# A change to a kernel

A Trainium2 kernel in Tile. Each change is traced through the code before it is run; then its result is given, and at the end why.

## The inputs

From the reference program:

~~~python
D_MODEL = 1024
BATCH = 1
SEQ = 512
DEPTH = 1
GRID_W = 64
CTX_LEN = 256
HEAD_DIM = 64
N_HEADS = 16
N_KV_HEADS = 4
GROUP = N_HEADS // N_KV_HEADS
ATTN_W = N_HEADS * HEAD_DIM
KV_W = N_KV_HEADS * HEAD_DIM
WINDOW = 128
ATTN_BLOCK = 128
ATTN_SCALE = HEAD_DIM ** -0.5
ROPE_BASE = 10000.0
ROPE_PAIRS = HEAD_DIM // 4
POOL_WINDOWS = (2, 4, 8, 16)
N_POOL_GROUPS = len(POOL_WINDOWS)
POOL_W = D_MODEL
POOL_GROUP_W = POOL_W // N_POOL_GROUPS
IN_W = ATTN_W + 2 * KV_W + POOL_W + 2 * D_MODEL
SPLIT_POINTS = (ATTN_W, ATTN_W + KV_W, ATTN_W + 2 * KV_W,
                ATTN_W + 2 * KV_W + POOL_W, ATTN_W + 2 * KV_W + POOL_W + D_MODEL)
N_EXPERTS = 32
TOP_K = 4
D_FF = D_MODEL
SWIGLU_ALPHA = 1.702
SWIGLU_LIMIT = 7.0
EXPERT_BLOCK = 128
NORM_EPS = 1e-5
NEG_INF = -1e30
kernel_name = 'hybrid_dit_gqa_pool_moe_block'
_drawn_inputs = setup_inputs
def setup_inputs(seed: int = 0) -> dict:
    key = jax.random.key(seed)
    ks = jax.random.split(key, 24)
    def nrm(k, shape, scale):
        return jax.random.normal(k, shape, jnp.float32) * scale
    D = D_MODEL
    return {
        'x': nrm(ks[0], (BATCH, SEQ, D), 1.0),
        'c': nrm(ks[1], (BATCH, D), 1.0),
        'ctx': nrm(ks[2], (BATCH, CTX_LEN, D), 1.0),
        'c_ctx': nrm(ks[3], (D,), 1.0),
        'w_ada': nrm(ks[4], (DEPTH, D, 6 * D), 0.5 * D ** -0.5),
        'b_ada': nrm(ks[5], (DEPTH, 6 * D), 0.02),
        'norm1_g': 1.0 + nrm(ks[6], (DEPTH, D), 0.02),
        'norm2_g': 1.0 + nrm(ks[7], (DEPTH, D), 0.02),
        'w_in': nrm(ks[8], (DEPTH, D, IN_W), D ** -0.5),
        'b_in': nrm(ks[9], (DEPTH, IN_W), 0.02),
        'attn_sink': nrm(ks[10], (DEPTH, N_HEADS), 0.5),
        'w_pool': nrm(ks[11], (DEPTH, N_POOL_GROUPS, POOL_GROUP_W, POOL_GROUP_W), POOL_GROUP_W ** -0.5),
        'pool_scale': 1.0 + nrm(ks[12], (DEPTH, POOL_W), 0.02),
        'w_attn_br': nrm(ks[13], (DEPTH, ATTN_W, D), ATTN_W ** -0.5),
        'w_pool_br': nrm(ks[14], (DEPTH, POOL_W, D), POOL_W ** -0.5),
        'w_out': nrm(ks[15], (DEPTH, D, D), D ** -0.5),
        'w_router': nrm(ks[16], (DEPTH, D, N_EXPERTS), D ** -0.5),
        'b_router': nrm(ks[17], (DEPTH, N_EXPERTS), 0.01),
        'w_gu': nrm(ks[18], (DEPTH, N_EXPERTS, D, 2 * D_FF), D ** -0.5),
        'b_gu': nrm(ks[19], (DEPTH, N_EXPERTS, 2 * D_FF), 0.02),
        'w_down': nrm(ks[20], (DEPTH, N_EXPERTS, D_FF, D), D_FF ** -0.5),
        'b_down': nrm(ks[21], (DEPTH, N_EXPERTS, D), 0.02),
        'final_g': 1.0 + nrm(ks[22], (D,), 0.02),
    }
def setup_inputs(seed=0):
    import zlib
    import numpy as np
    out = dict(_drawn_inputs(seed))
    spreads = {}
    factors = {'ctx': 3.335,
     'norm1_g': 8.0,
     'norm2_g': 19.682,
     'b_in': 6.552,
     'attn_sink': 8.0,
     'pool_scale': 7.963,
     'b_router': 48.84,
     'b_gu': 42.091,
     'b_down': 64.0,
     'final_g': 8.326}
    for name, (base, spread) in spreads.items():
        noise = np.random.default_rng([zlib.crc32(name.encode()), seed]).standard_normal(out[name].shape)
        drawn = base * np.exp(spread * noise) if base else spread * noise
        out[name] = __import__('jax').numpy.asarray(drawn.astype(out[name].dtype))
    for name, factor in factors.items():
        out[name] = (out[name] * factor).astype(out[name].dtype)
    return out
~~~

## The kernel

This version passes the check below. Parts that the changes do not touch are left out, as marked.

~~~python
from functools import partial
from contextlib import ExitStack
import numpy as np
import concourse.bass as bass
import concourse.tile as tile
from concourse import mybir
from concourse._compat import with_exitstack
F32 = mybir.dt.float32
F32R = mybir.dt.float32r
BF = mybir.dt.bfloat16
I32 = mybir.dt.int32
U32 = mybir.dt.uint32
# ... lines 13 to 15 left out
P = 128
D = 1024
L = 512
LC = 256
KT = D // P
NT = L // P
NTC = LC // P
HD = 64
NKV = 4
# ... lines 25 to 27 left out
NE = 32
TOPK = 4
CAP = 96
NBL = -(-L // CAP) - 1
MAXB = L * TOPK // CAP
LIMIT = 7.0
ALPHA = 1.702
# ... lines 35 to 38 left out
OQ, OK, OV, OU, OGA, OGP = 0, 1024, 1280, 1536, 2560, 3584
R_C, R_CC, R_N1, R_PS, R_BIN, R_BADA, R_END = 0, 8, 16, 24, 32, 68, 108
def shape_constants():
    pos = np.arange(L)
# ... lines 43 to 54 left out
    for g, w in enumerate(POOL_W):
        lo = np.clip(pos - w // 2, 0, L)
        hi = np.clip(pos + w // 2, 0, L)
# ... lines 58 to 60 left out
def body(ctx, tc, x, c, cx, c_ctx, w_ada, b_ada, norm1_g, norm2_g, w_in, b_in, attn_sink, w_pool,
# ... lines 62 to 70 left out
    w_gu, b_gu, w_down, b_down = w_gu[0], b_gu[0], w_down[0], b_down[0]
    out = out[0]
    cp = ctx.enter_context(tc.tile_pool(name="cp", bufs=1))
    sp = ctx.enter_context(tc.tile_pool(name="sp", bufs=1))
    wk = ctx.enter_context(tc.tile_pool(name="wk", bufs=1))
    ps = ctx.enter_context(tc.tile_pool(name="ps", bufs=1, space=bass.MemoryType.PSUM))
    dp = ctx.enter_context(tc.tile_pool(name="dp", bufs=1, space=bass.MemoryType.DRAM))
    def slot(i, shape, dt, name):
        return sp.tile(shape, dt, tag=f"s{i}", name=name)
    wac = {"i": 0}
    def wa(shape, dt, name, i=None):
        if i is None:
            i = wac["i"] % 2
            wac["i"] += 1
        return wk.tile(shape, dt, tag=f"wa{i}", bufs=1, name=name)
    def wb(shape, dt, name):
        return wk.tile(shape, dt, tag="wb", bufs=5, name=name)
    def small(shape, dt, name, bufs=4):
        return wk.tile(shape, dt, tag=f"sm_{name}", bufs=bufs, name=name)
    def ps_s(name):
        return ps.tile([P, 1024], F32, tag="S", bufs=2, name=name)
# ... lines 92 to 97 left out
    def split(hi, lo, raw, eng="act"):
# ... lines 99 to 105 left out
    def mm3(o, lh, ll, rh, rl, n, last=True, first=True):
# ... lines 107 to 113 left out
    ident = cp.tile([P, P], F32, name="ident")
    dve.tensor_scalar(ident, jp, 0.0, None, op0=ALU.is_equal)
# ... lines 116 to 135 left out
        raw = slot(RD[ring["r"] % len(RD)], [P, KT, 256], F32, name)
# ... lines 137 to 139 left out
    def hw(shape, dt, name):
        return wk.tile(shape, dt, tag="hw", bufs=4, name=name)
    def halves(raw, m, eng="act"):
        hi = hw([P, KT, P], F32R, "whi")
        lo = hw([P, KT, P], F32R, "wlo")
# ... lines 145 to 160 left out
    bv = wk.tile([1, 256], F32, tag="tv", bufs=1, name="bv")
# ... lines 162 to 167 left out
        act.activation(t, pt, AF.Identity, bias=bcol(off, m), scale=1.0)
# ... lines 169 to 183 left out
    def x_load(i):
        src = x if i < 2 else cx
        r0 = i * 256 if i < 2 else 0
        nc.sync.dma_start(xt[i], src[r0:r0 + 256].rearrange("(t p) n -> p t n", p=P))
    def wada_load(j):
        for part in (1, 0):
            i = (13, 14, 15, "wa", "wa")[(2 * j + 1 - part) % 5]
            raw = wa([P, KT, 256], F32, "wada") if i == "wa" else slot(i, [P, KT, 256], F32, "wada")
            c0 = part * D + j * 256
# ... lines 193 to 203 left out
        raw = wad.pop((j, 1))
# ... lines 205 to 341 left out
    def k_mm(m):
        wh, wl = kw[m]
# ... lines 344 to 378 left out
    def ada_load(q, s_):
        c0 = 2 * D + q * 256
        raw = slot(s_, [P, KT, 256], F32, "wada2")
# ... lines 382 to 394 left out
    def ada_out(q, raw):
        part, cc = divmod(q, 4)
# ... lines 397 to 462 left out
    def b_out1(U):
        U["tv"] = wk.tile([64, L], F32, tag="tv", bufs=1, name="tv")
# ... lines 465 to 483 left out
    post, lazy, due, cnt = [], [], [], [0]
# ... lines 485 to 560 left out
    tiles, srcs = [], []
# ... lines 562 to 566 left out
    for g in range(NKV):
        if g + 1 < NKV:
            c0 = OQ + (g + 1) * 256
            add_pair(w_in[:, c0:c0 + 256], [q_epi(g + 1, m) for m in range(2)])
        for _ in range(2):
            c0 = (OGA, OGP)[gi // KT] + (gi % KT) * P
# ... lines 573 to 578 left out
    def s_split(i, part):
# ... lines 580 to 585 left out
        hi, lo = wsp[i]
        src = raws[r][:, k, m * P:(m + 1) * P]
# ... lines 588 to 594 left out
    def stream():
        for i, (r, m, epi) in enumerate(tiles):
            while wdone.get(i, 0) < 2:
                run_lazy(1)
            hi, lo = wsp.pop(i)
# ... lines 600 to 623 left out
    at = [None] * NKV
    with tc.manual_schedule():
# ... lines 626 to 650 left out
        st = stream()
# ... lines 652 to 654 left out
        for u in range(NU + 2):
            Bp, Bu, A = Bu, A, (unit(u) if u < NU else None)
            g, n = divmod(u, 4)
            if u < NU and n == 0:
                if g + 1 < NKV:
                    qs_[g + 1] = slot(18 + (g + 1) % 2, [P, GRP, L], F32R, "qs")
            for k in range(SL):
                run_post()
                if Bu and Bu["n"] == 0 and k == 3:
                    at[Bu["g"]] = slot(4 + Bu["g"], [P, 2, 2, L], F32R, f"at{Bu['g']}")
                if A and k < GRP:
                    A["S", k] = ps_s("S")
                    att_scores(A["S", k], qs_[g], A["g"], A["n"], k, A["lo"], A["nl"])
# ... lines 668 to 674 left out
                q = ada_at.get(u - 1)
                if k == 5 and q is not None:
# ... lines 677 to 683 left out
                if A and 1 <= k <= GRP:
                    a_exp(A, k - 1, A.pop(("S", k - 1)))
# ... lines 686 to 695 left out
                for d in [d for d in due if d[0] <= cnt[0]]:
                    lazy.append(d[1])
                    due.remove(d)
                if k == 5 and q is not None:
# ... lines 700 to 702 left out
                if k == 0 and q is not None:
                    for kk in ADN[k]:
                        ada_mul_d(araw[q], kk)
                q = ada_at.get(u)
                if k and q is not None:
                    if k == 3:
                        ada_mul_p(araw[q])
                    for kk in ADN[k]:
                        ada_mul_d(araw[q], kk)
                wsum += FPW[k] * UW.get(u, 1.0)
# ... lines 713 to 724 left out
        lazy.extend(f for _, f in due)
        run_lazy(99)
    qs = qs_[3]
    if "kk" in dbg:
        for v in range(2):
            nc.sync.dma_start(dbg["kk"][v, :, :, 0:L], kkx[v].bitcast(F32))
            nc.sync.dma_start(dbg["kk"][v, :, :, L:], kkc[:, v].bitcast(F32))
# ... lines 732 to 734 left out
    if "at" in dbg:
        for g in range(NKV):
            nc.sync.dma_start(dbg["at"][g], at[g].bitcast(F32))
        return
    def bc_row(ap1d, n):
        return bass.AP(tensor=ap1d.tensor, offset=ap1d.offset, ap=[[0, P], [1, n]])
    inv = [slot(("17a", "17b")[i], [P, 2, L], F32, "inv") for i in range(2)]
    for i in range(2):
        nc.sync.dma_start(inv[i].rearrange("p g l -> p (g l)"),
                          bass.AP(tensor=cinv_t.tensor, offset=cinv_t.offset + 2 * i * L, ap=[[0, P], [1, 2 * L]]))
    po = [None] * 4
    mix = []
    def mix_g(g, df, wph, wpl):
        pg = slot(13 + g, [P, 2, 2, L], F32R, f"po{g}")
        po[g] = pg
        for m in range(2):
            ms = slice(m * P, (m + 1) * P)
# ... lines 752 to 755 left out
            act.activation(pg[:, 0, m, :], pt, AF.Copy, bias=0.0, scale=sc)
            dve.scalar_tensor_tensor(pg[:, 1, m, :], pt, sc, pg[:, 0, m, :].bitcast(F32),
                                     op0=ALU.mult, op1=ALU.subtract)
    for g, w in list(enumerate(POOL_W))[::-1]:
        raw = load_w(w_in[:, OU + g * 256:OU + (g + 1) * 256], "wu_")
        wpr = wk.tile([P, 2, 256], F32, tag="pl", bufs=3, name="wpr")
        nc.sync.dma_start(wpr, w_pool[g].rearrange("(k p) n -> p k n", p=P))
        wph = wk.tile([P, 2, 256], F32R, tag="ph", bufs=3, name="wph")
        wpl = wk.tile([P, 2, 256], F32R, tag="pl", bufs=3, name="wpl")
        split(wph, wpl, wpr)
        df = slot(18 + g % 2, [P, 2, 2, L], F32R, "diff")
        for m in range(2):
            wh, wl = halves(raw, m)
            pt = ps_any("ups")
            mm3(pt, wh, wl, hxa(0), hxa(1), KT)
            buf = wa([P, 3, L + 2 * PAD], F32, "ubuf")
# ... lines 772 to 774 left out
            act.activation(up[:, PAD:PAD + L], pt, AF.Identity, bias=bcol(OU, 2 * g + m), scale=1.0)
# ... lines 776 to 788 left out
        if mix:
            mix.pop()()
# ... lines 791 to 793 left out
    rowb = [wa([P, 2, D], F32, f"rowb{i}") for i in range(2)]
    g1b, s2b, t2b = rowb[0][:, 0], rowb[0][:, 1], rowb[1][:, 0]
    mg0 = [slot(("17a", "17b")[v], [P, 2, L], F32R, f"mg0{v}") for v in range(2)]
    mg = [slot(18 + i, [P, 2, 2, L], F32R, f"mg{i}") for i in range(2)]
    mgx = [[wk.tile([P, L], F32R, tag=("ph", "pl")[v], bufs=3, name="mgx") for m in range(2)]
# ... lines 799 to 803 left out
    ga_t = [slot(i, [P, 4, L], F32, f"gatedA{i}") for i in range(2)]
    def br_load(c8):
        wbr, cc = (w_attn_br, w_pool_br)[c8 // 4], c8 % 4
        return load_w(wbr[:, cc * 256:(cc + 1) * 256], "wbr_")
    def br_gate(mm):
        sg_ = wb([P, L], F32, "sg")
# ... lines 810 to 818 left out
    def wo_load(i):
        src = w_out[:, i * 256:(i + 1) * 256]
        if i > 1:
            return load_w(src, "wo")
        raw = slot(2 + i, [P, KT, 256], F32, "wo")
        nc.sync.dma_start(raw, src.rearrange("(k p) n -> p k n", p=P))
        return raw
    def wo_split(i, j):
        if j == 0:
            wsh[i] = slot((4, 6, 2, 0)[i], [P, KT, 256], F32R, f"woh{i}")
            ws[i] = slot((5, 7, 3, 1)[i], [P, KT, 256], F32R, f"wol{i}")
        k = slice(4 * j, 4 * j + 4)
        split(wsh[i][:, k], ws[i][:, k], wor[i][:, k])
    raw, braw, sgs = None, br_load(0), br_gate(0)
    adas = {NADA: ada_load(NADA, 2), NADA + 1: ada_load(NADA + 1, 3)}
    for dst, part in ((g1b, 2), (t2b, 3)):
        nc.sync.dma_start(dst, bc_row(adad[part - 2], D))
    for i in range(2 * KT):
# ... lines 837 to 843 left out
        act.activation(sg_, sg_, AF.Sigmoid)
        wh, wl = halves(raw, i % 2)
        pt = ps_any("brps")
        src = at if i < KT else po
        mm3(pt, wh, wl, hsel(src, 0), hsel(src, 1), KT)
        (fin_a if i < KT else fin_p)(i % KT, pt, sg_)
        if i == 1:
            mix.pop()()
        if i == 4:
            nc.sync.dma_start(s2b, bc_row(adad[2], D))
# ... lines 854 to 863 left out
        if q < 16:
# ... lines 865 to 867 left out
            else:
                ada_out(q, adas.pop(q))
# ... lines 870 to 880 left out
    h2d = dp.tile([L, D], F32, name="h2d")
    acc = dp.tile([L, D], F32, name="acc")
    for j in range(2):
        wo_split(3, j)
    n2row = hw([P, D], F32, "n2row")
# ... lines 886 to 889 left out
    dve.tensor_scalar(s2b, s2b, 1.0, None, op0=ALU.add)
    nc.sync.dma_start(n2row, bc_row(norm2_g[0], D))
    dve.tensor_mul(s2b, s2b, n2row)
    iota32 = cp.tile([P, NE], F32, name="iota32")
    pool.iota(iota32, pattern=[[1, NE]], base=0, channel_multiplier=0, allow_small_or_imprecise_dtypes=True)
    iota128 = cp.tile([P, P], F32, name="iota128")
    pool.iota(iota128, pattern=[[1, P]], base=1, channel_multiplier=0, allow_small_or_imprecise_dtypes=True)
    pcol = cp.tile([NE, 1], F32, name="pcol")
    pool.iota(pcol, pattern=[[0, 1]], base=0, channel_multiplier=1, allow_small_or_imprecise_dtypes=True)
    tokc = cp.tile([P, NT], F32, name="tokc")
    pool.iota(tokc, pattern=[[P, NT]], base=-int(BIG), channel_multiplier=1,
# ... lines 901 to 907 left out
    Mb = cp.tile([P, NT, NE], BF, name="Mb")
    G = cp.tile([P, NT, NE], F32, name="G")
    rank1 = cp.tile([P, NT, NE], F32, name="rank1")
    ss4 = cp.tile([P, NT, 4], F32, name="ss4")
    ss2 = cp.tile([P, NT], F32, name="ss2")
    rs2 = cp.tile([P, NT], F32, name="rs2")
    X1, H2, TK = [None] * NT, [None] * NT, [None] * NT
    ht = slot(16, [P, 2, KT, P], F32, "h2T")
    def w_load(t):
        xh = slot(13 + t % 3, [P, 2, D], F32, "xh")
        X1[t], H2[t] = xh[:, 0], xh[:, 1]
        nc.sync.dma_start(X1[t], x[t * P:(t + 1) * P])
    def n2_s(t, i):
        cs = slice(i * 256, (i + 1) * 256)
        dve.tensor_mul(H2[t][:, cs], X1[t][:, cs], s2b[:, cs])
    def w_out_q(t, i, late=False):
        ts, cs = slice(t * P, (t + 1) * P), slice(i * 256, (i + 1) * 256)
# ... lines 925 to 930 left out
        jk = wb([P, 256], F32, "jk")
# ... lines 932 to 937 left out
    def n2_h(t):
        h2 = H2[t]
        for i in range(2):
            cs = slice(i * L, (i + 1) * L)
            dve.scalar_tensor_tensor(h2[:, cs], h2[:, cs], rs2[:, t:t + 1], t2b[:, cs], op0=ALU.mult,
                                     op1=ALU.add)
# ... lines 944 to 947 left out
    def h2tr(t):
        h2, hv = H2[t], ht[:, t % 2]
        for i in range(2):
            pt = ps_s("h2ps")[:, 0:L]
            for k in range(4):
                pe.transpose(pt[:, k * P:(k + 1) * P], h2[:, (4 * i + k) * P:(4 * i + k + 1) * P], ident)
            act.copy(hv[:, 4 * i:4 * i + 4, :].rearrange("p k t -> p (k t)"), pt)
    def lgt(t):
# ... lines 956 to 959 left out
        lt_ = wk.tile([NE, P], F32, tag="ot", bufs=1, name="lgT")
        act.activation(lt_, pl_[0:NE, 0:P], AF.Identity, bias=br, scale=1.0)
        TK[t] = pl_, lt_
    def lgt_t(t):
        pl_, lt_ = TK[t]
        pe.transpose(pl_[:, P:P + NE], lt_, ident[0:NE, 0:NE])
# ... lines 966 to 969 left out
    def topk(*ts):
# ... lines 971 to 973 left out
        for k, t in enumerate(ts):
# ... lines 975 to 977 left out
        dve.tensor_scalar(nv, v8[:, :, 0], -1.0, None, op0=ALU.mult)
        ex = small([P, 2, TOPK], F32, "ex", 2)[:, 0:n]
        sm = small([P, 2], F32, "sm", 2)[:, 0:n]
        for k in range(n):
            act.activation(ex[:, k], v8[:, k, 0:TOPK], AF.Exp, bias=nv[:, k:k + 1], scale=1.0,
                           accum_out=sm[:, k:k + 1])
        oh4 = wb([P, 2, TOPK, NE], F32, "oh4")[:, 0:n]
        for k in range(n):
            dve.tensor_tensor(oh4[:, k], iota32[:, None, :].to_broadcast([P, TOPK, NE]),
                              i8[:, k, 0:TOPK, None].to_broadcast([P, TOPK, NE]), op=ALU.is_equal)
# ... lines 988 to 991 left out
    def tab_rank(t, eng):
        oh4 = TK[t][5][:, 0]
        bt = tab["b", t] = wb([P, TOPK, 3, NE], F32R, "tabB")
        dve.tensor_scalar(bt[:, :, 0, :], oh4, tokc[:, t:t + 1], None, op0=ALU.mult)
        rj = small([P, TOPK], F32, "rj", 2)
        tmp = wb([P, TOPK, NE], F32, "tabR")
        dve.tensor_mul(tmp, oh4, rank1[:, t, None, :].to_broadcast([P, TOPK, NE]))
        dve.reduce_sum(rj, tmp, axis=AX.X)
        at_ = tab["a", t] = wb([P, TOPK, CAP], F32R, "tabA")
        for j in range(TOPK):
            eng.tensor_scalar(at_[:, j, :], iota128[:, 0:CAP], rj[:, j:j + 1], None, op0=ALU.is_equal)
    def gates(t):
        a, b, n, sm, ex, oh4 = TK[t]
        dve.reciprocal(sm, sm)
        dve.tensor_mul(ex, ex, sm[:, :, None].to_broadcast([P, n, TOPK]))
        dve.tensor_mul(oh4, oh4, ex[:, :, :, None].to_broadcast([P, n, TOPK, NE]))
# ... lines 1008 to 1013 left out
    def tab_mm(t):
# ... lines 1015 to 1017 left out
        for j in range(TOPK):
            pe.matmul(tab["ps"][0:CAP, 0:3 * NE], tab["a", t][:, j, :],
                      tab["b", t][:, j].rearrange("p c e -> p (c e)"),
                      start=t == 0 and j == 0, stop=t == NT - 1 and j == TOPK - 1)
    def tab_out():
        o = tab["ps"][0:CAP, 0:3 * NE].rearrange("p (c e) -> p c e", c=3)
        dve.tensor_scalar(igs[0:CAP], o[:, 0, :], BIG, None, op0=ALU.add)
    def tab_gt():
        o = tab["ps"][0:CAP, 0:3 * NE].rearrange("p (c e) -> p c e", c=3)
        dve.reduce_sum(gts[0:CAP], o[:, 1:3, :].rearrange("p c e -> p e c"), axis=AX.X)
        dve.tensor_scalar(ltok[0:CAP], o[:, 0, NE - 1:NE], BIG, None, op0=ALU.add)
    def rnk(t):
        pr = ps_any("rkps")
        for tt in range(t):
# ... lines 1032 to 1055 stand in the diff
    g2r = hw([P, D], F32, "g2r")
    nc.sync.dma_start(g2r, bc_row(adad[3], D))
    ltok = cp.tile([P, 1], F32, name="ltok")
    def gather(ig):
        xg = xgb[mr["x"] % 2][0:CAP]
        mr["x"] += 1
        pool.indirect_dma_start(out=xg, out_offset=None, in_=h2d,
                                in_offset=bass.IndirectOffsetOnAxis(ap=ig, axis=0),
                                bounds_check=L - 1, oob_is_err=False)
        return xg
    def dyn_gather(dr, dc):
        oh = wk.tile([P, NT, CAP], F32R, tag="ph", bufs=3, name="oh")
        for t in range(NT):
            pool.tensor_scalar(oh[:, t, :], iota128[:, 0:CAP], dr[:, t:t + 1], None, op0=ALU.is_equal)
        sl = ps_b("PT", "slps")
        for t in range(NT):
            pe.matmul(sl[0:CAP, 0:4], oh[:, t, :], dc[:, t, :], start=t == 0, stop=t == NT - 1)
        ig = small([P, 1], I32, "ig")[0:CAP]
        dve.tensor_scalar(ig, sl[0:CAP, 0:1], BIG, None, op0=ALU.add)
        gt = small([P, 1], F32, "gt")[0:CAP]
        dve.reduce_sum(gt, sl[0:CAP, 2:4], axis=AX.X)
        return gather(ig), ig, gt
    def trans_split(src, hi, lo):
        pt = ps_b("PT", "trps")
        for k in range(4):
            pe.transpose(pt[:, k * CAP:(k + 1) * CAP], src[:, k * P:(k + 1) * P], ident[0:CAP, 0:CAP])
        split(hi, lo, pt[:, 0:4 * CAP].rearrange("p (k s) -> p k s", k=4))
    def prep_x(xg, i, xT):
        ks = slice(4 * i, 4 * i + 4)
# ... lines 1085 to 1099 stand in the diff
                                compute_op=ALU.add)
    bdn = []
    idt = cp.tile([P, NT], I32, name="idt")
    pool.iota(idt, pattern=[[P, NT]], base=0, channel_multiplier=1)
    abt = {}
    def f_gT():
        for i in range(2):
            bdn.append(wk.tile([NE, L], F32, tag="pl", bufs=3, name="bdn"))
            nc.sync.dma_start(bdn[i], b_down[:, i * L:(i + 1) * L])
        abt["gT"] = wk.tile([NE, L], F32, tag="pl", bufs=3, name="gT")
        pt = ps_b("PT", "gTps")
        for t in range(NT):
            pe.transpose(pt[0:NE, t * P:(t + 1) * P], G[:, t, :], ident)
        act.copy(abt["gT"], pt[0:NE, :])
    def f_abm(t, i):
        pt = ps_b("PT", "abps")
        pe.matmul(pt, abt["gT"][:, t * P:(t + 1) * P], bdn[i], start=True, stop=True)
        abt["ps"] = pt
    def f_abv(t, i):
        if i == 0:
            abt["y"] = hw([P, D], F32, "y")
# ... lines 1121 to 1180 stand in the diff
        cs = slice(n * L, (n + 1) * L)
        dve.scalar_tensor_tensor(st["y"][:, cs], st["dn"][n], st["gt"], g2r[0:CAP, cs], op0=ALU.mult,
                                 op1=ALU.mult)
        if st is ST[-1]:
            act.copy(fin["y"][0:CAP, 0, cs], st["y"][:, cs])
            if n == 0:
                fin_lo(st, 0)
        elif n == 1:
# ... lines 1189 to 1200 stand in the diff
    def fin_lo(st, n):
        cs = slice(n * L, (n + 1) * L)
        dve.tensor_sub(fin["y"][0:CAP, 1, cs], st["y"][:, cs], fin["y"][0:CAP, 0, cs].bitcast(F32))
    def fin_add(i, t):
        cs = slice(i * L, (i + 1) * L)
        pt = ps_s("fin")[:, 0:L] if t % 2 else ps_b("PT", "fin")
        xt_ = fin["x"][t]
        for v in range(2):
            pe.matmul(pt, fin["o"][0:CAP, t * P:(t + 1) * P], fin["y"][0:CAP, v, cs], start=v == 0, stop=v == 1)
        dve.tensor_add(xt_[:, 0, cs], xt_[:, 0, cs], pt)
        act.activation(fin["j"][:, cs], xt_[:, 0, cs], AF.Square, accum_out=ss3[:, t, i:i + 1])
        if t == 3:
            pool.tensor_mul(xt_[:, 1, cs], xt_[:, 0, cs], fin["g"][:, cs])
    def fin_out():
        xs, ssum = fin["x"], small([P, NT], F32, "fsum", 2)
        dve.reduce_sum(ssum, ss3, axis=AX.X)
        rsqrt(rs3, ssum, NT, "fin")
        for t in (0, 3, 1, 2):
            if t == 3:
                act.activation(xs[t][:, 1], xs[t][:, 1], AF.Copy, scale=rs3[:, t:t + 1])
            else:
                dve.scalar_tensor_tensor(xs[t][:, 1], xs[t][:, 0], rs3[:, t:t + 1], fin["g"], op0=ALU.mult,
                                         op1=ALU.mult)
            nc.sync.dma_start(out[t * P:(t + 1) * P], xs[t][:, 1])
    def fin_rest(first):
        for t in range(2):
            fin_add(0, t)
        if first:
            fin_lo(ST[-1], 1)
# ... lines 1230 to 1234 left out
    ss3 = cp.tile([P, NT, 2], F32, name="ss3")
    rs3 = cp.tile([P, NT], F32, name="rs3")
    def fin_oh():
        it = wk.tile([P, L], F32, tag="pl", bufs=3, name="iota512")
        pool.iota(it, pattern=[[1, L]], base=0, channel_multiplier=0, allow_small_or_imprecise_dtypes=True)
        fin["o"] = wk.tile([P, L], F32R, tag="pl", bufs=3, name="ohT")
        dve.tensor_scalar(fin["o"][0:CAP], it[0:CAP], ltok[0:CAP], None, op0=ALU.is_equal)
    def f_gather(e):
        st = ST[e]
        st["iscat"], st["gt"] = igs[0:CAP, e:e + 1], gts[0:CAP, e:e + 1]
        st["xg"] = gather(st["iscat"])
    def f_x(st, i):
        if i == 0:
            st["xT"] = new_xT()
        prep_x(st["xg"], i, st["xT"])
# ... lines 1250 to 1252 left out
    def f_cm():
        lt["p"] = ps_b("PT", "cnt")
        for t in range(NT):
            pe.matmul(lt["p"][0:NE, 0:1], Mb[:, t, :], onesb[:, 0:1], start=t == 0, stop=t == NT - 1)
    def f_cv():
        lw = lt["lw"] = wk.tile([NE, P], F32, tag="ot", bufs=1, name="lw")
        cnt, nb, fl = lw[:, 0:1], lw[:, 1:2], lw[:, 3:3 + NBL]
        dve.tensor_copy(cnt, lt["p"][0:NE, 0:1])
        dve.tensor_scalar(fl, iota32[0:NE, 1:NBL + 1], float(CAP), None, op0=ALU.mult)
# ... lines 1262 to 1265 left out
    def f_sm():
# ... lines 1267 to 1269 left out
    def f_sv():
# ... lines 1271 to 1277 left out
        dve.scalar_tensor_tensor(oh_, d_, 0.0, oh_, op0=ALU.is_ge, op1=ALU.mult)
        dve.tensor_scalar(lw[:, 64:64 + MAXB], oh_, pcol, None, op0=ALU.mult)
        dve.tensor_scalar(d_, d_, 1.0, float(CAP), op0=ALU.add, op1=ALU.mult)
        dve.tensor_mul(lw[:, 64 + MAXB:64 + 2 * MAXB], d_, oh_)
    def f_lm():
        lt["p"] = ps_b("PT", "lst2")
        pe.matmul(lt["p"][:, 0:2 * MAXB], onesf[0:NE, :], lt["lw"][:, 64:64 + 2 * MAXB], start=True, stop=True)
    def f_lv():
        dve.tensor_copy(lst.rearrange("p a b -> p (a b)"), lt["p"][:, 0:2 * MAXB])
# ... lines 1287 to 1361 stand in the diff
        for t in range(3):
            w_load(t)
        for c in range(2):
            do_load(c)
        for q, (t, i) in enumerate(units):
            w_out_q(t, i, q >= 14)
            if q in (3, 7):
                n2_r(t)
# ... lines 1370 to 1374 left out
            if q == 7:
                lgt(0)
                w_load(3)
            if q == 8:
                lgt_t(0)
                topk(0)
            if q == 9:
                h2tr(1)
                do_load(2)
                do_load(3)
            if q == 10:
                rnk(0)
                tab_rank(0, pool)
                gates(0)
                gates_g(0)
            if q == 11:
                lgt(1)
                do_load(4)
                do_hi(0)
                do_lo(0, pool)
            if q == 12:
                lgt_t(1)
                topk(1)
            if q == 13:
                rnk(1)
                n2_r(2)
                tab_rank(1, pool)
                gates(1)
                gates_g(1)
            if q == 14:
                n2_h(2)
                do_load(5)
                do_load(6)
        acc_out(2)
        h2_out(2)
        h2tr(2)
        n2_r(3)
        n2_s(3, 2)
        n2_s(3, 3)
        n2_h(3)
        h2_out(3)
        bg_load()
        do_load(7)
        do_load(8)
        do_hi(1)
        do_lo(1, pool)
        tab_mm(0)
        tab_mm(1)
        lgt(2)
        h2tr(3)
        lgt_t(2)
        topk(2)
        lgt(3)
        rnk(2)
        tab_rank(2, pool)
        gates(2)
        lgt_t(3)
        topk(3)
        do_hi(2)
        rnk(3)
        tab_mm(2)
        tab_rank(3, dve)
        gates(3)
        tab_mm(3)
        tab_out()
        f_gather(0)
        f_gather(1)
        do_load(9)
        acc_out(3)
        bg_hi()
        tab_gt()
        do_lo(2)
        gates_g(2)
        gates_g(3)
        for i in range(2):
# ... lines 1450 to 1478 stand in the diff
            nc.sync.dma_start(brow, b_gu[bass.ds(e, 1), :])
            dr = wb([P, NT], F32, "dr")
            thr = wb([P, 1], F32, "thr")
            dve.tensor_copy(thr, lst[:, 1, bass.ds(it, 1)])
            dve.tensor_copy(dr, rank1.rearrange("p t e -> p e t")[:, bass.ds(e, 1), :])
            dve.tensor_scalar(dr, dr, thr, None, op0=ALU.subtract)
            dg = wb([P, NT], F32, "dg")
            dve.tensor_copy(dg, G.rearrange("p t e -> p e t")[:, bass.ds(e, 1), :])
            dc = wb([P, NT, 4], F32R, "dc")
            dve.tensor_copy(dc[:, :, 0], tokc)
            dve.tensor_scalar(dc[:, :, 1], tokc, 0.0, None, op0=ALU.mult)
            dve.tensor_copy(dc[:, :, 2], dg)
            dve.tensor_sub(dc[:, :, 3], dg, dc[:, :, 2].bitcast(F32))
            def dbias(o, c0):
                pe.matmul(o, ones1[:, 0:CAP], brow[:, c0:c0 + L], start=False, stop=True)
            xg, iscat, gt = dyn_gather(dr, dc)
            xT = new_xT()
# ... lines 1496 to 1509 stand in the diff
        'w_pool', 'pool_scale', 'w_attn_br', 'w_pool_br', 'w_out', 'w_router', 'b_router', 'w_gu', 'b_gu',
        'w_down', 'b_down', 'final_g']
_OUTS = [((1, L, D), 'float32')]
def kernel(**inputs):
    import concourse.bacc as bacc
    from concourse.bass_utils import run_bass_kernel_spmd
    nc = bacc.Bacc("TRN2", target_bir_lowering=False, num_devices=1)
# ... lines 1517 to 1519 left out
    for name, a in named:
        arrays[f"in_{name}_dram"] = a
        args.append(nc.dram_tensor(f"in_{name}_dram", a.shape, mybir.dt.from_np(a.dtype),
                                   kind="ExternalInput").ap())
    for i, (shape, dtype) in enumerate(_OUTS):
        dt = mybir.dt.from_np(np.dtype(dtype))
        args.append(nc.dram_tensor(f"out_{i}_dram", shape, dt, kind="ExternalOutput").ap())
# ... lines 1527 to 1530 left out
~~~

## The check

Each version is built for the chip and then run in the instruction-level simulator with its race detector on. The run must end, and the outputs must be finite and agree with the reference within bounds. A version can fail by a data race, a semaphore race, a deadlock, NaN or inf, wrong values, a read of memory that it has not written, or a refusal by the build. The simulator fills memory that was never written with NaN and refuses most reads of bytes that still belong to an earlier tile. Tile gives a tile its slot at its first write; tiles of one tag take their slots in the order in which the code first writes them, while other ready work may be reordered; a deadlock over slots is found when the kernel is built.

## Change 1, to the kernel above

~~~diff
--- before.py
+++ after.py
@@ -1032,24 +1032,26 @@
             pe.matmul(pr[:, 0:NE], onesb, Mb[:, tt, :], start=tt == 0, stop=False)
         pe.matmul(pr[:, 0:NE], lstr, Mb[:, t, :], start=t == 0, stop=True)
         dve.scalar_tensor_tensor(rank1[:, t, :], pr[:, 0:NE], 1.0, Mb[:, t, :], op0=ALU.add, op1=ALU.mult)
-    RS, HS, LS = (9, "wa1", 4, 10, 5, 6, 3, 2), (7, 0, 1, 18), (14, 19, 16, 13)
-    R0 = (9, 10, 4, 5, 6, 3, 2)
-    mr = {"r": 0, "h": 0, "x": 0}
+    RS, HS, LS = (9, 10, 4, 5, 6, 3, 2, "wa1"), (7, 0, 1, 18), (14, 19, 16)
+    mr = {"r": 0, "h": 0, "l": 0, "x": 0}
     def mload(src):
-        r = mr["r"]
-        i = R0[r] if r < len(R0) else RS[(r - len(R0)) % len(RS)]
-        raw = wa([P, 4, L], F32, "mw", 1) if i == "wa1" else slot(i, [P, 4, L], F32, "mw")
+        i = RS[mr["r"] % len(RS)]
         mr["r"] += 1
+        raw = wa([P, 2, D], F32, "mw", 1) if i == "wa1" else slot(i, [P, 2, D], F32, "mw")
         nc.sync.dma_start(raw, src)
         return raw
+    def hi_tile():
+        mr["h"] += 1
+        return slot(HS[(mr["h"] - 1) % len(HS)], [P, 2, D], F32R, "mwh")
+    def lo_tile():
+        mr["l"] += 1
+        return slot(LS[(mr["l"] - 1) % len(LS)], [P, 2, D], F32R, "mwl")
     def msplit(raw):
-        hi = slot(HS[mr["h"] % len(HS)], [P, 4, L], F32R, "mwh")
-        lo = slot(LS[mr["h"] % len(LS)], [P, 4, L], F32R, "mwl")
-        mr["h"] += 1
+        hi, lo = hi_tile(), lo_tile()
         split(hi, lo, raw)
         return hi, lo
-    selm = cp.tile([2 * NE, NE], F32R, name="selm")
-    dve.tensor_add(selm, ident[0:2 * NE, 0:NE], ident[0:2 * NE, NE:2 * NE])
+    selm = cp.tile([P, NE], F32R, name="selm")
+    dve.tensor_add(selm, ident[:, 0:NE], ident[:, NE:2 * NE])
     xgb = [hw([P, D], F32, f"xgb{i}") for i in range(2)]
     for i in range(2):
         pool.memset(xgb[i][0:CAP], 0.0)
@@ -1085,15 +1087,17 @@
         trans_split(xg[:, i * L:(i + 1) * L], xT[:, 0, ks, :], xT[:, 1, ks, :])
     def new_xT():
         return wa([P, 2, KT, CAP], F32R, "xT", 0)
-    def new_aT(j):
-        return slot(("17a", "17b")[j], [P, 2, 4, CAP], F32R, f"aT{j}")
-    def mm_chunk(o, lhs, kh, w, first, last):
+    def mm_chunk(os_, lhs, w, first, last, by_half=False):
         wh, wl = w
-        for k in range(4):
-            kk = 4 * kh + k
-            for a, b in ((0, wh), (1, wh), (0, wl)):
-                pe.matmul(o, lhs(a, kk), b[:, k, :], start=first and k == 0 and a == 0 and b is wh,
-                          stop=last and k == 3 and b is wl)
+        seq = [(k, a, b, j) for a, b in ((0, wh), (1, wh), (0, wl)) for k in range(2) for j in range(2)]
+        if by_half:
+            seq = sorted(seq, key=lambda x: x[3])
+        seen, left = set(), [x[3] for x in seq]
+        for k, a, b, j in seq:
+            left.remove(j)
+            pe.matmul(os_[j], lhs(a, k), b[:, k, j * L:(j + 1) * L], start=first and j not in seen,
+                      stop=last and j not in left)
+            seen.add(j)
     def scatter(y, iscat):
         pool.indirect_dma_start(out=acc, out_offset=bass.IndirectOffsetOnAxis(ap=iscat, axis=0),
                                 in_=y, in_offset=None, bounds_check=L - 1, oob_is_err=False,
@@ -1121,60 +1125,64 @@
         dve.tensor_mul(abt["y"][:, i * L:(i + 1) * L], abt["ps"], g2r[:, i * L:(i + 1) * L])
         if i:
             scatter(abt["y"], idt[:, t:t + 1])
-    def chunk_src(e, kind, j, kh):
-        if kind == "d":
-            src, c0 = w_down, j * L
-        else:
-            src, c0 = w_gu, (D if kind == "l" else 0) + j * L
-        rows = slice(kh * 512, (kh + 1) * 512)
+    def chunk_src(e, kind, kk):
+        src, c0 = (w_down, 0) if kind == "d" else (w_gu, D if kind == "l" else 0)
+        rows = slice(kk * 256, (kk + 1) * 256)
         if isinstance(e, int):
-            return src[e, rows, c0:c0 + L].rearrange("(k p) n -> p k n", p=P)
-        return src[bass.ds(e, 1), rows, c0:c0 + L].rearrange("o (k p) n -> p (o k) n", p=P)
+            return src[e, rows, c0:c0 + D].rearrange("(k p) n -> p k n", p=P)
+        return src[bass.ds(e, 1), rows, c0:c0 + D].rearrange("o (k p) n -> p (o k) n", p=P)
     bg = {}
     def bg_load():
-        bg["r"] = slot(18, [2 * NE, 2 * D], F32, "bgr")
+        bg["r"] = slot(18, [P, 2 * D], F32, "bgr")
+        pool.memset(bg["r"][2 * NE:], 0.0)
         for i in range(2):
             nc.sync.dma_start(bg["r"][i * NE:(i + 1) * NE, :], b_gu)
     def bg_hi():
-        bg["h"] = slot(15, [2 * NE, 2 * D], F32R, "bgh")
+        bg["h"] = slot(15, [P, 2 * D], F32R, "bgh")
         act.copy(bg["h"], bg["r"])
     def bg_lo():
         hl = slice(NE, 2 * NE)
         dve.tensor_sub(bg["h"][hl], bg["r"][hl], bg["h"][hl].bitcast(F32))
     def sbias(e):
         def f(o, c0):
-            pe.matmul(o, selm[:, e:e + 1].to_broadcast([2 * NE, CAP]), bg["h"][:, c0:c0 + L], start=False,
+            pe.matmul(o, selm[:, e:e + 1].to_broadcast([P, CAP]), bg["h"][:, c0:c0 + L], start=False,
                       stop=True)
         return f
-    def chunk_mm(st, kind, j, kh, w):
+    def chunk_mm(st, kind, kk, w):
+        first, last = kk == 0, kk == 3
         if kind == "d":
-            if kh == 0 and j == 0:
+            if first:
                 st["dn"] = [ps_b(("PV", "PJ")[q], "dn")[0:CAP] for q in range(2)]
-            mm_chunk(st["dn"][j], lambda a, kk: st["aT"][kh][:, a, kk - 4 * kh, :], kh, w, kh == 0, kh == 1)
+            mm_chunk(st["dn"], lambda a, k: st["aT"][kk // 2][:, a, kk % 2 * 2 + k, :], w, first, last,
+                     last and st is ST[-1])
             return
-        if kh == 0:
-            st[kind] = ps_s("gu")[0:CAP, 0:L]
-        mm_chunk(st[kind], lambda a, kk: st["xT"][:, a, kk, :], kh, w, kh == 0, False)
-        if kh == 1:
-            st["bias"](st[kind], (D if kind == "l" else 0) + j * L)
+        if first:
+            st[kind] = ps_s("gu")[0:CAP, :]
+        halves_ = [st[kind][:, j * L:(j + 1) * L] for j in range(2)]
+        mm_chunk(halves_, lambda a, k: st["xT"][:, a, 2 * kk + k, :], w, first, False)
+        if last:
+            for j in range(2):
+                st["bias"](halves_[j], (D if kind == "l" else 0) + j * L)
     def f_gm(st):
-        st["gm"] = wb([P, L], F32, "gm")[0:CAP]
+        gs = slot(13, [P, 2, D], F32, "gs")
+        st["gm"], st["sl"] = gs[0:CAP, 0], gs[0:CAP, 1]
         dve.tensor_scalar(st["gm"], st["g"], LIMIT, None, op0=ALU.min)
     def f_sgm(st):
-        st["sgm"] = wb([P, L], F32, "sgm")[0:CAP]
-        act.activation(st["sgm"], st["gm"], AF.Sigmoid, scale=ALPHA)
+        act.activation(st["sl"], st["gm"], AF.Sigmoid, scale=ALPHA)
     def f_gs(st):
-        dve.tensor_mul(st["gm"], st["gm"], st["sgm"])
+        dve.tensor_mul(st["gm"], st["gm"], st["sl"])
     def f_av(st):
-        ln = wb([P, L], F32, "ln")[0:CAP]
-        dve.tensor_scalar(ln, st["l"], LIMIT, -LIMIT, op0=ALU.min, op1=ALU.max)
-        st["av"] = wk.tile([P, L], F32, tag="tv", bufs=1, name="av")[0:CAP]
-        dve.scalar_tensor_tensor(st["av"], ln, 1.0, st["gm"], op0=ALU.add, op1=ALU.mult)
+        dve.tensor_scalar(st["sl"], st["l"], LIMIT, -LIMIT, op0=ALU.min, op1=ALU.max)
+        dve.scalar_tensor_tensor(st["gm"], st["sl"], 1.0, st["gm"], op0=ALU.add, op1=ALU.mult)
     def f_aT(st, j):
         if j == 0:
-            st["aT"] = [None, None]
-        st["aT"][j] = new_aT(j)
-        trans_split(st["av"], st["aT"][j][:, 0], st["aT"][j][:, 1])
+            if st is ST[-1]:
+                both = wa([P, 2, 2, 4, CAP], F32R, "aTe", 0)
+                st["aT"] = [both[:, 0], both[:, 1]]
+            else:
+                st["aT"] = [slot(i, [P, 2, 4, CAP], F32R, "aT") for i in ("17a", "17b")]
+        t = st["aT"][j]
+        trans_split(st["gm"][:, j * L:(j + 1) * L], t[:, 0], t[:, 1])
     def f_y(st, n):
         if n == 0:
             st["y"] = hw([P, D], F32, "y")[0:CAP]
@@ -1189,12 +1197,14 @@
             scatter(st["y"], st["iscat"])
     fin = {}
     def fin_load():
-        fin["y"] = slot(3, [P, 2, D], F32R, "yhl")
-        fin["g"] = slot(2, [P, D], F32, "fgr")
+        s_ = [RS[i % len(RS)] for i in range(nch - len(RS), nch)]
+        fin["free"] = s_[6:]
+        fin["y"] = slot(s_[5], [P, 2, D], F32R, "yhl")
+        gj = slot(s_[3], [P, 2, D], F32, "fgj")
+        fin["g"], fin["j"] = gj[:, 0], gj[:, 1]
         nc.sync.dma_start(fin["g"], bc_row(final_g, D))
-        fin["j"] = slot(7, [P, D], F32, "fjk")
-        fin["x"] = [slot((4, 10, 5, 6)[t], [P, 2, D], F32, "fx") for t in range(NT)]
-        fx_load()
+        fin["x"] = [wa([P, 2, D], F32, "fx", 1) if i == "wa1" else slot(i, [P, 2, D], F32, "fx")
+                    for i in (s_[0], s_[1], s_[2], s_[4])]
     def fx_load():
         for t in range(NT):
             nc.sync.dma_start(fin["x"][t][:, 0], acc[t * P:(t + 1) * P])
@@ -1287,75 +1297,61 @@
         dve.tensor_copy(lsti[:, 0:MAXB], lt["p"][0:1, 0:MAXB])
     def f_regs():
         lt["n"] = nc.values_load(lsti[0:1, MAXB:MAXB + 1], min_val=0, max_val=MAXB)
-    GU = [(kind, j, kh) for j in range(2) for kind in "gl" for kh in range(2)]
-    DN = [("d", n, kh) for kh in range(2) for n in range(2)]
     ST = [dict(bias=sbias(e)) for e in range(NE)]
     chunks = []
-    for e in range(NE + 1):
-        if e < NE:
-            chunks += [(e,) + s_ for s_ in GU[0:2]]
-        if e > 0:
-            chunks += [(e - 1,) + s_ for s_ in DN[2:4]]
-        if e < NE:
-            chunks += [(e,) + s_ for s_ in GU[2:8] + DN[0:2]]
+    for e in range(NE):
+        chunks += [(e, kind, kk) for kind in "gl" for kk in range(4)]
+        if e:
+            chunks += [(e - 1, "d", kk) for kk in range(4)]
+    chunks += [(NE - 1, "d", kk) for kk in range(4)]
+    idx = {c: i for i, c in enumerate(chunks)}
+    nch = len(chunks)
     raws, spl = {}, {}
     def do_load(c):
-        if c < len(chunks):
+        if c < nch:
             raws[c] = mload(chunk_src(*chunks[c]))
     def do_hi(c):
-        if c < len(chunks):
+        if c < nch:
             raw = raws.pop(c)
-            hi = slot(HS[mr["h"] % len(HS)], [P, 4, L], F32R, "mwh")
-            lo = slot(LS[mr["h"] % len(LS)], [P, 4, L], F32R, "mwl")
-            mr["h"] += 1
+            hi = hi_tile()
             act.copy(hi, raw)
-            spl[c] = (hi, lo, raw)
+            spl[c] = (hi, raw)
     def do_lo(c, eng=dve):
-        if c < len(chunks):
-            hi, lo, raw = spl[c]
+        if c < nch:
+            hi, raw = spl[c]
+            lo = lo_tile()
             eng.tensor_sub(lo, raw, hi.bitcast(F32))
+            spl[c] = (hi, lo)
     RGE = 12
-    PLO = (381,)
     due = {}
-    early = (f_gm, f_abv, f_cv, f_sv, f_lv)
     def at(c, fn, *a):
         due.setdefault(c, []).append((fn, a))
-    base = 0
     for e in range(NE):
-        st, n = ST[e], base
-        w = 2 if e else 0
-        pos = lambda s_: n + s_ - (0 if s_ < 2 else 2 - w)
-        nx = pos(12)
-        at(pos(2 if e else 4), f_gm, st), at(pos(2 if e else 4), f_sgm, st), at(pos(3 if e else 5), f_gs, st)
-        last = e == NE - 1
-        at(pos(6), f_av, st)
-        if not last:
-            at(pos(8), f_aT, st, 0)
-        at(pos(8), f_gm, st), at(pos(8), f_sgm, st), at(pos(9), f_gs, st)
-        if last:
-            at(pos(8), f_aT, st, 0)
-        at(pos(10), f_av, st)
-        at(pos(11) if last else nx, f_aT, st, 1)
-        at(nx + (1 if last else 3), f_y, st, 0), at(nx + (2 if last else 4), f_y, st, 1)
-        if not last:
-            at(pos(10), f_x, ST[e + 1], 0), at(pos(11), f_x, ST[e + 1], 1)
+        st = ST[e]
+        g, l, d = (idx[e, kind, 0] for kind in "gld")
+        at(g + 4, f_gm, st), at(g + 4, f_sgm, st), at(g + 5, f_gs, st)
+        at(l + 4, f_av, st)
+        t0 = idx[e + 1, "g", 0] if e + 1 < NE else l + 4
+        at(t0 + 1, f_aT, st, 0), at(t0 + 2, f_aT, st, 1)
+        at(d + 4, f_y, st, 0), at(d + 4, f_y, st, 1)
+        if e + 1 < NE:
+            x0 = idx[e - 1, "d", 0] if e else l + 4
+            at(x0 + (1 if e else 0), f_x, ST[e + 1], 0), at(x0 + (2 if e else 0), f_x, ST[e + 1], 1)
+        if e + 2 < NE:
+            at(g + 3, f_gather, e + 2)
         if e == 1:
-            at(pos(5), f_gT)
+            at(g + 1, f_gT)
         if 2 <= e < 2 + NT:
-            at(pos(5), f_abm, e - 2, 0), at(pos(7), f_abv, e - 2, 0)
-            at(pos(9), f_abm, e - 2, 1), at(pos(10), f_abv, e - 2, 1)
+            at(g + 1, f_abm, e - 2, 0), at(g + 3, f_abv, e - 2, 0)
+            at(l + 1, f_abm, e - 2, 1), at(l + 3, f_abv, e - 2, 1)
         if e == 8:
-            at(pos(5), f_cm), at(pos(7), f_cv), at(pos(9), f_sm), at(pos(10), f_sv)
+            at(g + 1, f_cm), at(g + 3, f_cv), at(l + 1, f_sm), at(l + 3, f_sv)
         if e == 9:
-            at(pos(5), f_lm), at(pos(7), f_lv)
+            at(g + 1, f_lm), at(g + 3, f_lv)
         if e == RGE:
-            at(pos(5), f_regs)
-        if e + 2 < NE:
-            at(pos(7), f_gather, e + 2)
-        if last:
-            at(nx, fin_oh), at(nx, fin_load)
-        base = nx
-    LR, LS_ = len(RS), len(HS) - 1
+            at(g + 1, f_regs)
+    at(nch - 6, fin_oh), at(nch - 5, fin_load), at(nch - 2, fx_load)
+    LS_ = len(HS) - 1
     with tc.manual_schedule():
         units = [(t, i) for t in range(2) for i in range(4)] + [(t, i) for i in range(2) for t in (2, 3)]
         units += [(t, i) for t in (2, 3) for i in (2, 3)]
@@ -1450,29 +1446,18 @@
             f_x(ST[0], i)
         bg_lo()
         do_load(10)
-        nc_ = len(chunks)
-        los = {c: [c + LS_] for c in range(nc_)}
-        los[nc_ - 5], los[nc_ - 4], los[nc_ - 3] = [], [nc_ - 2], [nc_ - 1]
-        for c in range(nc_ + 1):
+        for c in range(nch + 1):
             do_hi(c + LS_)
-            fs = due.pop(c, [])
-            tail = c >= nc_ - 8
-            for fn, a in fs:
-                if fn in early or tail:
-                    fn(*a)
-            for cc in los.get(c, []):
-                do_lo(cc, pool if cc in PLO else dve)
-            do_load(c + LS_ + LR)
-            for fn, a in fs:
-                if fn not in early and not tail:
-                    fn(*a)
-            if c < len(chunks):
-                e, kind, j, kh = chunks[c]
-                chunk_mm(ST[e], kind, j, kh, spl.pop(c)[0:2])
+            for fn, a in due.pop(c, []):
+                fn(*a)
+            if c < nch:
+                e, kind, kk = chunks[c]
+                chunk_mm(ST[e], kind, kk, spl.pop(c))
+            do_lo(c + LS_)
+            do_load(c + LS_ + len(RS))
         fin_rest(True)
-        HS, LS, RS = (0, 1), LS[0:2], (9, 13)
+        HS, LS, RS = (0, 1), (14, 19), fin["free"]
         mr["r"] = 0
-        R0 = ()
         with tc.For_i(0, lt["n"], 1) as it:
             e = nc.values_load(lsti[0:1, bass.ds(it, 1)], min_val=0, max_val=NE - 1)
             brow = slot(15, [1, 2 * D], F32, "brow")
@@ -1496,14 +1481,18 @@
             for i in range(2):
                 prep_x(xg, i, xT)
             st = dict(xT=xT, iscat=iscat, gt=gt, bias=dbias)
-            for kind, j, kh in GU + DN:
-                chunk_mm(st, kind, j, kh, msplit(mload(chunk_src(e, kind, j, kh))))
-                if kind == "g" and kh == 1:
+            for kind in "gld":
+                for kk in range(4):
+                    chunk_mm(st, kind, kk, msplit(mload(chunk_src(e, kind, kk))))
+                if kind == "g":
                     f_gm(st), f_sgm(st), f_gs(st)
-                if kind == "l" and kh == 1:
-                    f_av(st), f_aT(st, j)
-                if kind == "d" and kh == 1:
-                    f_y(st, j)
+                for j in range(2):
+                    if kind == "l":
+                        if j == 0:
+                            f_av(st)
+                        f_aT(st, j)
+                    if kind == "d":
+                        f_y(st, j)
             fx_load()
             fin_rest(False)
 _INS = ['x', 'c', 'ctx', 'c_ctx', 'w_ada', 'b_ada', 'norm1_g', 'norm2_g', 'w_in', 'b_in', 'attn_sink',
~~~

### Trace

1. Diff in order.
   - `RS` becomes an eight-entry ring used from the first load, `R0` goes, and `LS` drops slot 13. `hi_tile`/`lo_tile` get separate counters, and raw/hi/lo become `[P, 2, D]`.
   - `selm`, `bgr` and `bgh` grow to 128 partitions.
   - `mm_chunk` now covers 256 rows by 1024 columns in two banks.
   - `chunk_src` and `chunk_mm` follow; `st["g"]`/`st["l"]` take a whole `S` tile (two banks).
   - `gm`/`sl` move to slot 13, and the last expert's aT to wa0.
   - `fin_load` derives its slots from `RS`.
   - The chunk list, due table, main loop and dynamic loop are rewritten.

2. Sizes. `[P, 2, D]` F32 is 2*1024*4 = 8192 bytes, the same as `[P, 4, L]`. The bgr row is 2048*4 = 8192 bytes, as before; only partitions grow. The new `aTe` is 2*2*4*96*4 = 6144 bytes in wa0, which already held `[P, 2, D]` or `xT`. No growth, so this closes.

3. Chunk positions. Expert 0: g 0-3, l 4-7. Expert e>=1: g at 12e-4, l at 12e, d of e-1 at 12e+4. Expert 31: g 368, l 372, d30 376-379, d31 380-383. So `nch` = 384.

4. Prelude ring. Loads 0-6 take 9, 10, 4, 5, 6, 3, 2, the same as the old `R0`. Load 7 takes wa1 and load 8 slot 9. Is wa1 still a rowb tile? `n2_h(3)`, the last printed reader of `t2b`, precedes `bg_load()`, and `do_load(7)` comes after it. The old load 8 took wa1 at nearly the same spot. Slot 9 held raw 0, whose `do_lo(0, pool)` ran at q=11. Load 9 takes slot 10, with raw 1 read by `do_lo(1, pool)` beforehand. Load 10 takes slot 4, after `do_lo(2)`. Closed.

5. Main loop rings. At trip c: hi(c+3), due, mm(c), lo(c+3), load(c+11). Trip 0: hi(3) takes slot 18, whose bgr was last read by `bg_lo()` before the loop. lo(3) takes slot 14, held by lo(0), whose matmuls were just issued. Load 11 takes `RS[3]` = 5, raw 3, just read by lo(3). Trip 100: hi(103) takes index 3, last user 99; lo(103) index 1, last user 100; load 111 index 7, last user 103. Trip 380: hi(383), lo(383), no load. `spl[c]` is `(hi, raw)` only until `do_lo` makes it `(hi, lo)`, three trips before `spl.pop(c)`. No cyclic wait.

6. `mm_chunk`. For `g`: seq has 12 entries; `start=first and j not in seen` gives one start per half. Each half is 512 fp32, one whole bank, so neither start clears the other's bits: the Trainium skill's PSUM page limits the clear to the bank of the output. `last` is False, and the bias with `stop=True` follows on both halves. For `d`, `stop=last and j not in left` fires at the last entry of each half. Sorting by j keeps this. Row index 2*kk+k matches `xT`; `kk // 2` with `kk % 2 * 2 + k` matches aT. Columns for `l` start at D. Values agree.

7. Bias rows. `pool.memset(bg["r"][2 * NE:], 0.0)` fills partitions 64-127 and two DMAs fill 0-63, so `act.copy` over 128 rows reads only written bytes. Rows 64-127 of `selm` are ident columns 0-63, zero there. Zero times zero adds nothing. Rows 32-63 become the residual through `bg_lo`. Closed.

8. `S` tiles, two buffers. g(e) is read by `f_gm` at 12e; g(e+1) starts at 12e+8. l(e) is read by `f_av` at 12e+4; l(e+1) starts at 12e+12. Both readers are issued first. dn(e) is read at 12e+20, and the next dn starts at 12e+28, except that d31 starts at 380, the trip in which dn(30) is read, again with the reader issued first.

9. Slot 13. `f_gm` at c=4 follows `acc_out(3)` and `h2_out(3)`. In steady state it is written at 12e and last read by `f_aT` at 12e+10, while the next `f_gm` comes at 12e+12. Only `[0:CAP]` is written and read; `sl` is written by the sigmoid, read by `f_gs`, then overwritten by `f_av`. For expert 0: `f_av` at 8, `f_aT` at 9 and 10.

10. aT and xT. aT(e) is written at 12e+9 and +10; d(e-1) ends at 12e+7 and d(e) starts at 12e+16. The last expert writes at 377 and 378 while d30 reads 17a/17b until 379; it uses wa0, whose xT was last read by chunk 375. xT(e+1) is written at 12e+5 and +6, after l(e) ended at 12e+3. For e=0 both parts run at c=8 before chunk 8's matmuls, after chunk 7.

11. Gathers and y. Gather e+2 at 12e-1 reuses the buffer of ST[e], read at 12e-7 and 12e-6. Gather 2 at c=3 reuses ST[0]'s buffer, read before the loop; gather 3 at 11 follows `f_x(ST[1])` at 8. The hw tag has four buffers: two `xgb`, `g2r`, one y. `f_y` of e-2 runs at 12e-4; abt's y lives from 12e-1 to 12e+3; the next `f_y` is at 12e+8. No overlap.

12. PT tiles. Does `f_abm` leave a PT tile live across another PT user? At c=21: `f_aT(ST[1], 0)` then `f_abm`; at 22 `f_aT(ST[1], 1)`; at 23 `f_abv`. With one buffer the transposes at 22 would wait on `f_abv`, which sits behind the aT residual on DVE: a cycle. With two buffers the tile at 22 takes the one that `f_aT(0)` releases. The same pattern holds for `f_cm`/`f_cv` and `f_lm`/`f_lv`. The buffer count of PT is in left-out lines. The tag `S` takes four banks of eight, leaving four for the rest, so two are possible but not shown. The earlier schedule kept these intervals clear of other PT tiles. This point stays open.

13. Finish. `range(nch-8, nch)` starts at 376, a multiple of 8, so `s_` equals `RS`. fx uses 9, 10, 4, 6, y uses 3, g/j use 5, and free is (2, "wa1"). The first write at 379 goes to slot 5, raw 379, whose lo was issued at 376. `fx_load` at 382 follows scatter 30 at 380; expert 31 is added through `fin["o"]`, made at 378. `f_y` for ST[31] at 384 is reached, since the loop runs `nch + 1` trips.

14. Dynamic loop. It uses slots 0, 1, 14, 19, 2, wa1, 13, 17a, 17b, 15 and wa0, none held by `fin`. Each chunk is loaded, split and multiplied in turn; `f_av` runs once, then both `f_aT`, then both `f_y`. `RS` is reassigned in the function whose closures read it, so `mload` sees the new ring.

15. Weighing. Rings, indices, start flags and lifetimes close. The riskiest new reuse that closes is the three-slot `LS` ring, closed by `do_lo(c + LS_)` coming after `chunk_mm`. The remaining risk is a slot deadlock over PT if that tag has one buffer, which the printed lines do not show. The forecast is a pass, with deadlock as the likeliest alternative.

Verdict before the run: it passes the check (chance of passing: 75 in 100).

### Result

The version passed the check. It also gave the right result on a Trainium2 chip.

## Why change 1 passed

A near version deadlocked:

~~~text
DeadlockException: Deadlock detected!
Tile mw_14238 (needed by I-14239, InstDMACopy from kernel.py::1041) is waiting for a slot of tag 's9' of pool 'sp' (bufs=1); all of that tag's slots are held by fx_14020.
If the tiles on a line above must be live at the same time, raise bufs= for their tag or give some of them another tag.
  line 1510, in kernel: with tile.TileContext(nc) as tc:
~~~

From that version to this one (the hunks that bear on the fault; 7 others are left out):

~~~diff
--- before.py
+++ after.py
@@ -1033,6 +1033,6 @@
         pe.matmul(pr[:, 0:NE], lstr, Mb[:, t, :], start=t == 0, stop=True)
         dve.scalar_tensor_tensor(rank1[:, t, :], pr[:, 0:NE], 1.0, Mb[:, t, :], op0=ALU.add, op1=ALU.mult)
-    RS, HS = (9, 10, 4, 5, 14, 6, 3, 2, 19, "wa1", 16), (7, 0, 1, 18)
-    mr = {"r": 0, "h": 0, "x": 0}
+    RS, HS, LS = (9, 10, 4, 5, 6, 3, 2, "wa1"), (7, 0, 1, 18), (14, 19, 16)
+    mr = {"r": 0, "h": 0, "l": 0, "x": 0}
     def mload(src):
         i = RS[mr["r"] % len(RS)]
@@ -1195,11 +1198,12 @@
     fin = {}
     def fin_load():
-        s_ = [RS[i % len(RS)] for i in range(len(chunks) - len(RS), len(chunks))]
-        fin["y"] = slot(s_[4], [P, 2, D], F32R, "yhl")
+        s_ = [RS[i % len(RS)] for i in range(nch - len(RS), nch)]
+        fin["free"] = s_[6:]
+        fin["y"] = slot(s_[5], [P, 2, D], F32R, "yhl")
         gj = slot(s_[3], [P, 2, D], F32, "fgj")
         fin["g"], fin["j"] = gj[:, 0], gj[:, 1]
         nc.sync.dma_start(fin["g"], bc_row(final_g, D))
         fin["x"] = [wa([P, 2, D], F32, "fx", 1) if i == "wa1" else slot(i, [P, 2, D], F32, "fx")
-                    for i in (s_[0], s_[1], s_[2], s_[5])]
+                    for i in (s_[0], s_[1], s_[2], s_[4])]
     def fx_load():
         for t in range(NT):
@@ -1441,15 +1446,16 @@
             f_x(ST[0], i)
         bg_lo()
+        do_load(10)
         for c in range(nch + 1):
             do_hi(c + LS_)
             for fn, a in due.pop(c, []):
                 fn(*a)
-            do_lo(c + LS_)
             if c < nch:
                 e, kind, kk = chunks[c]
-                chunk_mm(ST[e], kind, kk, spl.pop(c)[0:2])
-                do_load(c + len(RS))
+                chunk_mm(ST[e], kind, kk, spl.pop(c))
+            do_lo(c + LS_)
+            do_load(c + LS_ + len(RS))
         fin_rest(True)
-        HS, RS = (0, 1), (9, 10)
+        HS, LS, RS = (0, 1), (14, 19), fin["free"]
         mr["r"] = 0
         with tc.For_i(0, lt["n"], 1) as it:
~~~

The easiest place to break is the handover of weight slots to the dynamic loop. `fx` tiles stay live there, because `fx_load()` and `fin_rest(False)` use `fin["x"]` inside it, so `mload` must rotate over other slots. The line that ensures this is `fin["free"] = s_[6:]`, used by `HS, LS, RS = (0, 1), (14, 19), fin["free"]`.

Here `nch` is 384 and `RS` has eight entries, so `s_` starts at 376 % 8 = 0. `fx` takes 9, 10, 4 and 6, `fin["y"]` takes 3, and g and j share 5. The loop loads into 2 and wa1.

The near version had eleven entries: 373 % 11 = 10, so `s_` began 16, 9, 10, 4, 5, 14. Its `fx` took 16, 9, 10 and 14, yet the loop set `RS = (9, 10)` with `mr["r"] = 0`. The first `mload` there asks for s9, which matches `mw_14238` waiting on tag 's9' held by `fx_14020`. That this is the loop's first load is likely, since the message names only the tile and the DMA. The rule comes from the code and the message: with bufs=1, a tag's next tile waits until the previous one is released.

The trace in hindsight. The forecast was right. Steps 13 and 14 decided it: `fx` on 9, 10, 4 and 6, free slots 2 and wa1, and "none held by `fin`". Step 15 ranked the three-slot `LS` ring as the riskiest reuse instead of this handover.

Recounted: `nch` 384, `aTe` 6144 bytes, twelve matmuls per `mm_chunk` call, `f_aT` at 21 and 22, `f_abm` at 21 and `f_abv` at 23.

Step 12 left the PT buffer count open as it is not printed; the build completed, so that cycle does not occur. Step 9's start for slot 13 rested on the left-out bodies of `acc_out` and `h2_out`, and the pass settles that too.

To carry over. When a change alters the length or order of a slot ring, recompute which slots the long-lived end tiles take and check that they are disjoint from the slots a later loop rotates over, including its first load.
